# A change to a kernel

A Trainium2 kernel in raw Bass. Each change is traced through the code before it is run; then its result is given, and at the end why.

## The inputs

From the reference program:

~~~python
D_MODEL = 1024
BATCH = 1
SEQ = 256
DEPTH = 2
CHUNK = 64
N_MEM = 256
EPS = 1e-6
MEM_HEADS = 4
MEM_HEAD_DIM = 64
MEM_WIDTH = MEM_HEADS * MEM_HEAD_DIM
MAIN_WIDTH = D_MODEL - MEM_WIDTH
GLA_HEADS = 4
GLA_KEY_WIDTH = MAIN_WIDTH // 2
GLA_DK = GLA_KEY_WIDTH // GLA_HEADS
GLA_DV = MAIN_WIDTH // GLA_HEADS
GLA_GATE_RANK = 16
GLA_GATE_TAU = 16.0
FOX_HEADS = 12
FOX_HEAD_DIM = MAIN_WIDTH // FOX_HEADS
FOX_QBLOCK = 128
D_FF = 2816
N_EXPERTS = 8
TOP_K = 2
N_A_LAYERS = DEPTH // 2
N_B_LAYERS = DEPTH - N_A_LAYERS
N_DENSE = (DEPTH + 1) // 2
N_MOE = DEPTH // 2
A_IN_WIDTH = 2 * GLA_KEY_WIDTH + 2 * MAIN_WIDTH + GLA_GATE_RANK + MEM_WIDTH
B_IN_WIDTH = MAIN_WIDTH + MEM_WIDTH
KV_WIDTH = 2 * MAIN_WIDTH + FOX_HEADS
kernel_name = 'hybrid_gla_fox_yoco_moe_encoder'
_drawn_inputs = setup_inputs
def setup_inputs(seed: int = 0) -> dict:
    key = jax.random.key(seed)
    ks = jax.random.split(key, 24)
    f32 = jnp.float32
    def nrm(k, shape, fan_in):
        return jax.random.normal(k, shape, f32) * (fan_in ** -0.5)
    def gain(k, shape):
        return 1.0 + 0.02 * jax.random.normal(k, shape, f32)
    return {
        'x': jax.random.normal(ks[0], (BATCH, SEQ, D_MODEL), f32),
        'mem': jax.random.normal(ks[1], (BATCH, N_MEM, D_MODEL), f32),
        'norm_mix': gain(ks[2], (DEPTH, D_MODEL)),
        'norm_mem': gain(ks[3], (DEPTH, D_MODEL)),
        'norm_ffn': gain(ks[4], (DEPTH, D_MODEL)),
        'norm_kv': gain(ks[5], (D_MODEL,)),
        'norm_final': gain(ks[6], (D_MODEL,)),
        'w_in_a': nrm(ks[7], (N_A_LAYERS, D_MODEL, A_IN_WIDTH), D_MODEL),
        'w_gla_gate2': nrm(ks[8], (N_A_LAYERS, GLA_GATE_RANK, GLA_KEY_WIDTH), GLA_GATE_RANK),
        'b_gla_gate2': 0.01 * jax.random.normal(ks[9], (N_A_LAYERS, GLA_KEY_WIDTH), f32),
        'gla_onorm': gain(ks[10], (N_A_LAYERS, GLA_DV)),
        'w_in_b': nrm(ks[11], (N_B_LAYERS, D_MODEL, B_IN_WIDTH), D_MODEL),
        'w_kv': nrm(ks[12], (D_MODEL, KV_WIDTH), D_MODEL),
        'b_forget': 3.0 + 0.5 * jax.random.normal(ks[13], (FOX_HEADS,), f32),
        'w_mem_kv': nrm(ks[14], (DEPTH, D_MODEL, 2 * MEM_WIDTH), D_MODEL),
        'w_out': nrm(ks[15], (DEPTH, MAIN_WIDTH + MEM_WIDTH, D_MODEL), MAIN_WIDTH + MEM_WIDTH),
        'w_ff_gate': nrm(ks[16], (N_DENSE, D_MODEL, D_FF), D_MODEL),
        'w_ff_up': nrm(ks[17], (N_DENSE, D_MODEL, D_FF), D_MODEL),
        'w_ff_down': nrm(ks[18], (N_DENSE, D_FF, D_MODEL), D_FF),
        'w_router': nrm(ks[19], (N_MOE, D_MODEL, N_EXPERTS), D_MODEL),
        'w_moe_gate': nrm(ks[20], (N_MOE, N_EXPERTS, D_MODEL, D_FF), D_MODEL),
        'w_moe_up': nrm(ks[21], (N_MOE, N_EXPERTS, D_MODEL, D_FF), D_MODEL),
        'w_moe_down': nrm(ks[22], (N_MOE, N_EXPERTS, D_FF, D_MODEL), D_FF),
    }
def setup_inputs(seed=0):
    import zlib
    import numpy as np
    out = dict(_drawn_inputs(seed))
    spreads = {}
    factors = {'norm_mem': 3.531,
     'norm_kv': 3.634,
     'norm_final': 20.676,
     'b_gla_gate2': 13.149,
     'gla_onorm': 3.046,
     'norm_ffn': 2.976}
    for name, (base, spread) in spreads.items():
        noise = np.random.default_rng([zlib.crc32(name.encode()), seed]).standard_normal(out[name].shape)
        drawn = base * np.exp(spread * noise) if base else spread * noise
        out[name] = __import__('jax').numpy.asarray(drawn.astype(out[name].dtype))
    for name, factor in factors.items():
        out[name] = (out[name] * factor).astype(out[name].dtype)
    return out
~~~

## The kernel

This version passes the check below. Parts that the changes do not touch are left out, as marked.

~~~python
import concourse.bass as bass
from concourse import mybir
from contextlib import ExitStack
import numpy as np
F32 = mybir.dt.float32
F32R = mybir.dt.float32r
I32 = mybir.dt.int32
U32 = mybir.dt.uint32
ALU = mybir.AluOpType
ACT = mybir.ActivationFunctionType
AX = mybir.AxisListType.X
P = 128
D = 1024
KC = D // P
S = 256
# ... lines 16 to 26 left out
FC = 256
NF = DFF // FC
NE = 8
CAP = 128
UNIT = 4096
DOWN = 2048
NBODY = 2 * NF
TURNS = NE // 2
GU_SLOTS = (0, 1, 2) * 6 + (0, 1, 0, 2)
GU_PARTS, D_PARTS = 4, 2
NEG = -1e30
def constant_columns():
    at, cols = {}, 0
    for name, n in (("ident", P), ("tri16", P), ("tri", P), ("ones", P), ("levels", LEVELS * P),
                    ("causal", 3 * P), ("slots", 2 * P), ("earlier", NE * NE), ("mhalf", 8)):
        at[name] = (cols, n)
        cols += n
    return at, cols
def constant_table():
    at, cols = constant_columns()
    c = np.zeros((P, cols), np.float32)
# ... lines 48 to 65 left out
def early_jobs():
# ... lines 67 to 80 left out
    names = [f"TK{i}" for i in range(4)] + ["FG", "FK0", "FK1", "FK2", "CC"]
    names += ["FV00", "FV10", "FV01", "FV11", "FQ0", "FQ1", "FQ2", "MQ1"]
# ... lines 83 to 95 left out
        for fc in range(NF):
# ... lines 97 to 101 left out
def program(nc, a, table, out):
    at, ncols = constant_columns()
    ctx = ExitStack()
    with ctx:
# ... lines 106 to 109 left out
        def sem(name):
            if name not in sems:
                sems[name] = ctx.enter_context(nc.semaphore(name))
            return sems[name]
        X, CONST, SMALLS, ROW = 0, 2048, 4096, 4736
        XS, MIXED, HT, EXTRA = 5760, 7808, 9856, 11904
        RAW, SPLIT = 16104, 16104 + 4 * UNIT
# ... lines 117 to 125 left out
        raw = place("raw", RAW, 4 * UNIT).rearrange("p (s n) -> p s n", s=4)
        raw_down = raw[:, 3, :].rearrange("p (s n) -> p s n", s=2)
        arena = place("arena", SPLIT, 4 * UNIT + 2 * DOWN)
        gu_hi, gu_lo = ([place(f"gu_{n_}{i}", SPLIT + (2 * i + j) * UNIT, UNIT, F32R) for i in range(2)]
# ... lines 130 to 134 left out
        over = place("over", SMALLS + 616, 2, I32)
# ... lines 136 to 196 left out
        e_sg, e_h = place("expert_silu", at_, FC), place("expert_h", at_ + FC, FC)
# ... lines 198 to 205 left out
        square = {n: w(2) for n in ("x", "mem", "ffn0", "kv", "ffn1", "final")}
# ... lines 207 to 226 left out
        per, e_fill = [0] * 8, {}
# ... lines 228 to 231 left out
        for k in range(2):
# ... lines 233 to 237 left out
            fills = [n + TURNS * m_ for n, m_ in zip(fills, per)]
# ... lines 239 to 244 left out
        def filled(eng, name):
            b, n = fill[name]
            eng.wait_ge(sem(f"bank{b}_full"), n)
# ... lines 248 to 258 left out
        def e_count(T, u, name, less=0):
            (k, t_), turns = T, 0
            if u < 0:
                u, turns = u + 2, 1
            b, i = e_fill[u, name]
            i += start[k][b] - turns * per[b] - less
            assert i > 0
            return b, t_ * per[b] + i
        def count_filled(eng, count):
            eng.wait_ge(sem(f"bank{count[0]}_full"), count[1])
        def count_read(eng, count):
            eng.wait_ge(sem(f"bank{count[0]}_read"), count[1])
        def e_filled(eng, T, u, name):
            count_filled(eng, e_count(T, u, name))
        def e_read(eng, T, u, name):
            count_read(eng, e_count(T, u, name))
        def e_free(eng, T, u, name):
            count_read(eng, e_count(T, u, name, less=1))
        def e_bank(name):
            return psum[e_fill[0, name][0]]
        def e_full_sem(name):
            return sem(f"bank{e_fill[0, name][0]}_full")
        def e_read_sem(name):
            return sem(f"bank{e_fill[0, name][0]}_read")
        def chunk_done(eng, T, j):
            u, fc = divmod(j, NF)
            if fc == NF - 1:
                e_filled(eng, T, u, "D1")
            else:
                n = T[1] + TURNS * T[0]
                eng.wait_ge(sem("expert_chunks"), n * (2 * (NF - 1)) + ((NF - 1) * u + fc + 1))
        def chunk_no(n, j):
            return n * NBODY + (NF + j)
        def cols(wt, lo, hi):
            return wt.rearrange("(p c) n -> p c n", c=KC)[:, :, lo:hi]
        w_in_a, w_in_b = a["w_in_a"][0], a["w_in_b"][0]
        GLA_UNITS = [
            ("gates", 0, cols(w_in_a, 2304, 2576), "MQ"),
            ("q", 1, cols(w_in_a, 0, 384), "Q1"),
            ("k", 2, cols(w_in_a, 384, 768), "K1"),
            ("mem0", 3, cols(a["w_mem_kv"][0], 0, 512), "VM0"),
            ("v0", 1, cols(w_in_a, 768, 1152), "V10"),
            ("v1", 2, cols(w_in_a, 1152, 1536), "V11"),
            ("mem1", 0, cols(a["w_mem_kv"][1], 0, 512), "VM1"),
            ("r0", 3, cols(w_in_a, 1536, 1920), "R10"),
            ("r1", 1, cols(w_in_a, 1920, 2304), "R11"),
            ("out0a", 2, cols(a["w_out"][0], 0, 512), "WA1"),
# ... lines 306 to 322 stand in the diff
            arrived[name], unit_slot[name] = loaded[s_], s_
        for f_ in range(NF):
            loaded[DENSE_GU[f_]] += 32
            arrived[f"gu{f_}"] = loaded[DENSE_GU[f_]]
        for name, s_, _, _ in FOX_UNITS:
            loaded[s_] += 16
            arrived[name], unit_slot[name] = loaded[s_], s_
        DENSE_DOWN = [16 * (f_ // 2 + 1) for f_ in range(NF)]
        down_loaded = [16 * len(range(s_, NF, 2)) for s_ in range(2)]
        def weights(eng, name):
            s_ = unit_slot[name]
            eng.wait_ge(sem(f"raw{s_}_loaded"), arrived[name])
            src = next(u[2] for u in GLA_UNITS + FOX_UNITS if u[0] == name)
            return piece(raw[:, s_, :], 0, KC, src.shape[2])
        def piece(slot, lo, nc_, n):
            return slot[:, lo:lo + nc_ * n].rearrange("p (c n) -> p c n", c=nc_)
        def gu_arrived(eng, n, j):
            s_ = GU_SLOTS[j]
            eng.wait_ge(sem(f"raw{s_}_loaded"), n * (32 * GU_SLOTS.count(s_)) + (loaded[s_] + 32 * GU_SLOTS[:j + 1].count(s_)))
            return raw[:, s_, :]
        def dense_gu_arrived(eng, fc):
            eng.wait_ge(sem(f"raw{DENSE_GU[fc]}_loaded"), arrived[f"gu{fc}"])
        def down_arrived(eng, n, j):
            s_ = j % 2
            eng.wait_ge(sem(f"down{s_}_loaded"), n * (16 * NF) + (down_loaded[s_] + 16 * (j // 2 + 1)))
            return raw_down[:, s_, :]
        def fox_head_done(eng, h):
            if h % 4 == 3:
                filled(eng, f"FO{h // 4}")
            else:
                eng.wait_ge(sem("fox_heads"), 3 * (h // 4) + h % 4 + 1)
        SMALL = 16 * 16
        def overflow(eng, second_pass):
            eng.wait_ge(sem("overflow_known"), 1)
            most = eng.value_load(over[0:1, 0:1], min_val=0, max_val=S)
            with eng.If(most > CAP):
                second_pass()
        block = ctx.enter_context(nc.Block())
        @block.sync
        def _(sp):
            def unit(name, s_, src):
                n = src.shape[2]
                sp.dma_start(piece(raw[:, s_, :], 0, KC, n), src).then_inc(sem(f"raw{s_}_loaded"), 16)
            def gate_up(s_, wg, wu):
                for i, src in enumerate((wg, wu)):
# ... lines 368 to 373 stand in the diff
                    filled(sp, last[s_])
                unit(name, s_, src)
                last[s_] = job
            wg, wu, wd = a["w_ff_gate"][0], a["w_ff_up"][0], a["w_ff_down"][0]
            for f_ in range(NF):
                s_ = DENSE_GU[f_]
                if f_ < 3:
                    filled(sp, last[s_])
# ... lines 382 to 392 stand in the diff
                    filled(sp, last[s_])
                elif s_ == 3:
                    sp.wait_ge(sem("down_split"), D_PARTS * NF)
                else:
                    was = max(f_ for f_ in range(NF) if DENSE_GU[f_] == s_)
                    sp.wait_ge(sem("gu_split"), GU_PARTS * (was + 1))
                unit(name, s_, src)
                last[s_] = job
            def expert_gate_up(e, j):
                lo = (j % NF) * FC
                gate_up(GU_SLOTS[j], *(a[wt][0, bass.ds(e, 1), :, lo:lo + FC].rearrange("a (p c) n -> (a p) c n", c=KC)
                                       for wt in ("w_moe_gate", "w_moe_up")))
            def expert_down(e, j):
# ... lines 406 to 433 stand in the diff
            experts(0)
            overflow(sp, lambda: experts(1))
            for b in range(TB):
                sp.wait_ge(sem("out_ready"), b + 1)
                sp.dma_start(out[0, b * P:(b + 1) * P, :], xs[:, b, :]).then_inc(sem("stored"), 16)
            sp.wait_ge(sem("stored"), 32)
        @block.scalar
        def _(act):
            act.dma_start(x[:, :, :], a["x"].rearrange("a (b p) d -> p (a b) d", p=P)).then_inc(sem("x_loaded"), 16)
            act.dma_start(mixed[:, :, :], a["mem"].rearrange("a (b p) d -> p (a b) d", p=P)).then_inc(sem("mem_loaded"), 16)
            def evacuate(name, outs_ins):
                filled(act, name)
                for o, i, sc in outs_ins:
                    last = nc.scalar.activation(o, i, ACT.Copy, scale=sc)
                last.then_inc(read_sem(name), 1)
            def split_high(src, dst, parts, done, which=None):
                n = src.shape[1] // parts
                for i in range(parts) if which is None else which:
                    nc.scalar.activation(dst[:, n * i:n * i + n], src[:, n * i:n * i + n], ACT.Copy).then_inc(sem(done), 1)
            for name, src in (("x", x), ("mem", mixed)):
                act.wait_ge(sem(f"{name}_loaded"), 16)
                for b in range(TB):
                    if name == "mem":
                        act.wait_ge(sem("squares_x"), b + 1)
                    nc.scalar.activation(prod[b], src[:, b, :], ACT.Square,
                                         accum_out=square[name][:, b:b + 1]).then_inc(sem(f"squares_{name}"), 1)
            act.wait_ge(sem("small_loaded"), SMALL)
            def two_chunks(name, dst, gain, i):
                return [(dst[:, 2 * i + j, :], bank(name)[:, 256 * j:256 * j + 256], gains[gain][:, 2 * i + j:2 * i + j + 1])
                        for j in range(2)]
            for i in (0, 2):
                evacuate(f"TX{i}", two_chunks(f"TX{i}", hT, "mix0", i))
            act.wait_ge(sem("gate_abs"), 1)
            nc.scalar.activation(ez, ez, ACT.Exp).then_inc(sem("gate_exp"), 1)
            act.wait_ge(sem("gate_exp"), 1)
            nc.scalar.activation(ez, ez, ACT.Ln, bias=1.0).then_inc(sem("gate_log"), 1)
            for i in range(2):
                evacuate(f"Q{i}", [(qT[0:DK, 512 * i:512 * i + 512], bank(f"Q{i}")[0:DK, :], DK ** -0.5)])
            for i in range(2):
                evacuate(f"K{i}", [(kT[0:DK, 512 * i:512 * i + 512], bank(f"K{i}")[0:DK, :], 1.0)])
            for i in (0, 2):
                evacuate(f"TM{i}", two_chunks(f"TM{i}", mT0, "mem0", i) + two_chunks(f"TM{i}", mT1, "mem1", i))
            def two_heads(name, dst, scale):
                src = bank(name)[:, :].rearrange("p (a s) -> p a s", a=2)
                return [(dst[0:64, j::2, :], src[64 * j:64 * j + 64], scale) for j in range(2)]
            evacuate("MQ", two_heads("MQ", mqT0, MD ** -0.5))
# ... lines 480 to 483 left out
            def softmax_mem(layer, name, i, first):
                b, j = divmod(i, 2)
                act.wait_ge(sem("mem_max"), first + i + 1)
                pmx, p_ = m_max[layer], (pm0, pm1)[layer]
                for h in range(2):
                    last = nc.scalar.activation(p_[:, b, 2 * j + h, :], bank(name)[:, 256 * h:256 * h + 256], ACT.Exp,
                                                bias=pmx[:, b, 2 * j + h:2 * j + h + 1],
                                                accum_out=m_sum[layer][:, 4 * b + 2 * j + h:4 * b + 2 * j + h + 1])
                last.then_inc(read_sem(name), 1)
            level_exp(0)
            evacuate("V00", [(val[:, 0, 0:384], bank("V00")[:, 0:384], 1.0)])
            level_exp(1)
            evacuate("V10", [(val[:, 1, 0:384], bank("V10")[:, 0:384], 1.0)])
            level_exp(2)
            level_exp(3)
            evacuate("VM1", [(vm1[:, :, :].rearrange("p b n -> p (b n)"), bank("VM1")[:, :], 1.0)])
            level_exp(4)
            softmax_mem(0, "SM0", 0, 0)
            softmax_mem(0, "SM1", 1, 0)
            level_exp(5)
            softmax_mem(0, "SM2", 2, 0)
            softmax_mem(0, "SM3", 3, 0)
            act.wait_ge(sem("decay_diff"), LEVELS + 1)
            nc.scalar.activation(decay[0:DK, :], bT[0:DK, :], ACT.Exp).then_inc(sem("decay_exp"), 1)
            act.wait_ge(sem("key_diff"), 1)
            nc.scalar.activation(bT[0:DK, :], bT[0:DK, :], ACT.Exp).then_inc(sem("key_exp"), 1)
            evacuate("KH0", [(khat[:, 0, :, :].rearrange("p h k -> p (h k)"), bank("KH0")[:, 0:384], 1.0)])
            evacuate("KH1", [(khat[:, 1, :, :].rearrange("p h k -> p (h k)"), bank("KH1")[:, 0:384], 1.0)])
            for i in range(2):
                for b in range(TB):
                    filled(act, f"R{b}{i}")
                    if b + i == 0:
                        read(act, "TM3")
                    nc.scalar.activation(mixed[:, b, 384 * i:384 * i + 384], bank(f"R{b}{i}")[:, 0:384],
                                         ACT.Silu).then_inc(read_sem(f"R{b}{i}"), 1)
            for i in (0, 2):
                evacuate(f"PM{i}", [(pmT0[:, i % 2, i // 2, :, :].rearrange("p h t -> p (h t)"), bank(f"PM{i}")[:, :], 1.0)])
            act.wait_ge(sem("key_prod"), 1)
            for b in range(TB):
                for i in range(2):
                    filled(act, f"O{b}{i}")
                    for h in range(2):
                        n = 4 * b + 2 * i + h
                        nc.scalar.activation(decay[:, 192 * (n % 4):192 * (n % 4) + 192], bank(f"O{b}{i}")[:, 192 * h:192 * h + 192],
                                             ACT.Square, accum_out=o_sq[:, n:n + 1]).then_inc(sem("o_squares"), 1)
                    if b == 0 and i == 1:
                        act.wait_ge(sem("o_squares"), 4)
            for i in (0, 2):
# ... lines 532 to 540 stand in the diff
                read(act, last)
                for b in range(TB):
                    nc.scalar.activation(xs[:, b, :], x[:, b, :], ACT.Square,
                                         accum_out=square[name][:, b:b + 1]).then_inc(sem(f"squares_{name}"), 1)
            x_squares("ffn0", "WB1")
            for i in range(4):
                filled(act, f"TF{i}")
                for o, src, gain in two_chunks(f"TF{i}", d_xT[0], "ffn0", i):
                    last = nc.scalar.activation(o, src, ACT.Copy, scale=gain)
                last.then_inc(sem("dense_x_high"), 1)
            def dense_gu_high(fc, which):
                if fc >= NF:
                    return
                if 0 in which:
                    dense_gu_arrived(act, fc)
                    if fc >= 2:
                        filled(act, f"G{fc - 2}_1")
                split_high(raw[:, DENSE_GU[fc], :], gu_hi[fc % 2], GU_PARTS, "gu_high", which)
            def dense_down_high(fc):
                if fc >= NF:
                    return
                act.wait_ge(sem(f"down{fc % 2}_loaded"), DENSE_DOWN[fc])
# ... lines 563 to 568 stand in the diff
                    if fc > 0:
                        read(act, f"G{fc - 1}_{b}")
                    nc.scalar.activation(d_sg[:, b, :], bank(f"G{fc}_{b}")[:, 0:FC], ACT.Silu).then_inc(sem("dense_silu"), 1)
                dense_gu_high(fc + 2, (0, 1))
                filled(act, f"T{fc}")
                if fc > 0:
                    act.wait_ge(sem("dense_chunks"), fc)
                nc.scalar.activation(d_hT[0][:, :, :].rearrange("p j t -> p (j t)"), bank(f"T{fc}")[:, :],
                                     ACT.Copy).then_inc(sem("dense_hT_high"), 1)
                dense_gu_high(fc + 2, (2, 3))
                dense_down_high(fc + 1)
            x_squares("kv", "Y3")
            for i in (0, 2):
                evacuate(f"TK{i}", two_chunks(f"TK{i}", hT, "kv", i) + two_chunks(f"TK{i}", hT2, "mix1", i))
            act.wait_ge(sem("forget_abs"), 1)
            nc.scalar.activation(fe, fe, ACT.Exp).then_inc(sem("forget_exp"), 1)
            act.wait_ge(sem("forget_exp"), 1)
            nc.scalar.activation(fe, fe, ACT.Ln, bias=1.0).then_inc(sem("forget_log"), 1)
            for i in range(3):
                evacuate(f"FK{i}", [(fkT[0:64, 4 * i + j:4 * i + j + 3:2, :],
                                     bank(f"FK{i}")[64 * j:64 * j + 64, :].rearrange("p (a s) -> p a s", a=2), 1.0) for j in range(2)])
            filled(act, "CC")
            nc.scalar.activation(negcT[0:FH, :], bank("CC")[0:FH, 0:256], ACT.Copy, scale=-1.0)
            nc.scalar.activation(cT[0:FH, :], bank("CC")[0:FH, 0:256], ACT.Copy).then_inc(read_sem("CC"), 1)
            read(act, "CC")
            act.wait_ge(sem("aug_set"), 2)
            act.dma_start(fkT[64:65, :, :], negcT[0:FH, :]).then_inc(sem("aug_loaded"), 16)
            act.dma_start(fqT[65:66, :, :], cT[0:FH, :]).then_inc(sem("aug_loaded"), 16)
            for b in range(TB):
                evacuate(f"FV{b}0", [(val[:, b, 0:384], bank(f"FV{b}0")[:, 0:384], 1.0)])
            for i in range(3):
                evacuate(f"FQ{i}", [(fqT[0:64, 4 * i + j:4 * i + j + 3:2, :],
                                     bank(f"FQ{i}")[64 * j:64 * j + 64, :].rearrange("p (a s) -> p a s", a=2), FD ** -0.5) for j in range(2)])
            evacuate("MQ1", two_heads("MQ1", mqT1, MD ** -0.5))
            for i in range(4):
                softmax_mem(1, f"N{i}", i, 4)
            act.wait_ge(sem("fox_max"), 1)
            for h in range(FH):
                for b in range(TB):
                    lo, hi = (0, 128) if b == 0 else (128, 384)
                    if h % 4 == 0 and b == 0 and h > 0:
                        act.wait_ge(sem("fox_max"), h // 4 + 1)
                    nc.scalar.activation(logits[:, h, lo:hi], logits[:, h, lo:hi], ACT.Exp, bias=f_max[:, 2 * h + b:2 * h + b + 1],
                                         accum_out=f_sum[:, 2 * h + b:2 * h + b + 1]).then_inc(sem("fox_exp"), 1)
            for i in (0, 2):
                evacuate(f"PN{i}", [(pmT1[:, i % 2, i // 2, :, :].rearrange("p h t -> p (h t)"), bank(f"PN{i}")[:, :], 1.0)])
            for h in range(0, FH, 2):
# ... lines 616 to 621 left out
            for j in range(2):
                split_high(gu_arrived(act, 0, j), gu_hi[j], GU_PARTS, "gu_high")
            split_high(down_arrived(act, 0, 0), down_hi, D_PARTS, "down_high")
# ... lines 625 to 632 left out
            def gu_high(n, T, j, which):
# ... lines 634 to 636 left out
                split_high(raw[:, GU_SLOTS[j], :], gu_hi[j % 2], GU_PARTS, "gu_high", which)
            def down_high(n, T, j):
                src = down_arrived(act, n, j)
                chunk_done(act, T, j - 1)
                split_high(src, down_hi, D_PARTS, "down_high")
# ... lines 642 to 646 left out
            def experts(k):
                def turn(t_, final):
                    T, n = (k, t_), t_ + TURNS * k
                    for j in range(NBODY):
                        u, fc = divmod(j, NF)
                        ahead2 = None if final and j + 2 >= NBODY else ((n, T, j + 2) if j + 2 < NBODY else (n + 1, (k, t_ + 1), j + 2 - NBODY))
                        ahead1 = None if final and j + 1 >= NBODY else ((n, T, j + 1) if j + 1 < NBODY else (n + 1, (k, t_ + 1), 0))
                        e_filled(act, T, u, f"G{fc}")
                        e_read(act, T, (j - 1) // NF, f"G{(j - 1) % NF}")
                        nc.scalar.activation(e_sg[0:CAP, :], e_bank(f"G{fc}")[0:CAP, 0:FC],
                                             ACT.Silu).then_inc(sem("expert_silu"), 1)
                        if ahead2:
                            gu_high(*ahead2, (0, 1))
# ... lines 660 to 667 left out
                        if ahead2:
                            gu_high(*ahead2, (2, 3))
# ... lines 670 to 678 left out
                if k > 0:
                    for j in range(2):
                        gu_high(TURNS * k, (k, 0), j, range(GU_PARTS))
                    down_high(TURNS * k, (k, 0), 0)
                tokens(around[k]["GH0"], around[k]["GH1"])
                with act.Fori(0, TURNS - 1) as t_:
                    turn(t_, False)
                turn(TURNS - 1, True)
# ... lines 687 to 689 left out
            for b in range(TB):
                nc.scalar.activation(xs[:, b, :], x[:, b, :], ACT.Square,
                                     accum_out=square["final"][:, b:b + 1]).then_inc(sem("squares_final"), 1)
        @block.gpsimd
        def _(pool):
# ... lines 695 to 703 left out
            loads += [(w2[0:RANK, :], a["w_gla_gate2"][0]), (w2[RANK:RANK + 1, :], a["b_gla_gate2"]),
                      (wf, cols(a["w_kv"], 1536, 1548)), (wr, cols(a["w_router"][0], 0, NE)),
# ... lines 706 to 712 left out
            for name in ("x", "mem", "gla", "ffn0", "kv", "ffn1", "final"):
# ... lines 714 to 721 left out
        def _(dve):
# ... lines 723 to 727 left out
            def evacuate(name, outs_ins):
                filled(dve, name)
# ... lines 730 to 774 left out
            def level_prod(n):
# ... lines 776 to 780 left out
                if n >= 2:
                    filled(dve, f"L{n - 2}_1")
# ... lines 783 to 786 left out
            def level_mask(n):
                for b in range(TB):
                    filled(dve, f"L{n}_{b}")
# ... lines 790 to 798 left out
            def mem_max(layer, name, i):
                b, j = divmod(i, 2)
                filled(dve, name)
# ... lines 802 to 837 left out
            filled(dve, "L4_1")
            nc.vector.tensor_tensor(prod[0][0:DK, :], decay[0:DK, :], qT[0:DK, :], ALU.mult).then_inc(sem("query_prod"), 1)
            dve.wait_ge(sem("key_exp"), 1)
            filled(dve, "L5_1")
            nc.vector.tensor_tensor(prod[1][0:DK, :], bT[0:DK, :], kT[0:DK, :], ALU.mult).then_inc(sem("key_prod"), 1)
            for c in range(3):
                for i in range(2):
                    name = f"U{c}_{i}"
                    filled(dve, name)
                    if c == 0:
                        ins = nc.vector.tensor_copy(state[0:DK, 0, 2 * i:2 * i + 2, :].rearrange("k h v -> k (h v)"),
                                                    bank(name)[0:DK, 0:384])
                        if i == 0:
                            dve.wait_ge(sem("key_prod"), 1)
                    else:
                        for j in range(2):
                            h = 2 * i + j
                            ins = nc.vector.scalar_tensor_tensor(
                                state[0:DK, c, h, :], state[0:DK, c - 1, h, :], alast[0:DK, 4 * h + c:4 * h + c + 1],
                                bank(name)[0:DK, 192 * j:192 * j + 192], ALU.mult, ALU.add)
                    ins.then_inc(read_sem(name), 1)
                read(dve, f"U{c}_1")
            def memory_values(layer, name, scores):
                read(dve, scores)
                link(nc.vector.reciprocal(m_inv[layer], m_sum[layer]))
                filled(dve, name)
                inv = m_inv[layer].rearrange("p (b h) -> p b h", b=TB)
                for b in range(TB):
                    last = nc.vector.tensor_tensor(
                        mixed[:, b, MAIN:D].rearrange("p (h n) -> p h n", h=MH),
                        bank(name)[:, 256 * b:256 * b + 256].rearrange("p (h n) -> p h n", h=MH),
                        inv[:, b, :].unsqueeze(2).to_broadcast([P, MH, MD]), ALU.mult)
                last.then_inc(read_sem(name), 1)
            for i in (1, 3):
                evacuate(f"PM{i}", [(pmT0[:, i % 2, i // 2, :, :].rearrange("p h t -> p (h t)"), bank(f"PM{i}")[:, :], None)])
            memory_values(0, "MV", "SM3")
            dve.wait_ge(sem("o_squares"), 8)
            nc.vector.tensor_scalar(o_mean, o_sq, 1.0 / DV, EPS, ALU.mult, ALU.add).then_inc(sem("mean_gla"), 1)
            dve.wait_ge(sem("rstd_gla"), 1)
            read(dve, "R11")
            for b in range(TB):
                for i in range(2):
                    for h in (2 * i, 2 * i + 1):
                        part = mixed[:, b, DV * h:DV * (h + 1)]
                        last = nc.vector.scalar_tensor_tensor(part, bank(f"O{b}{i}")[:, DV * (h % 2):DV * (h % 2) + DV],
                                                              o_rstd[:, 4 * b + h:4 * b + h + 1], part, ALU.mult, ALU.mult)
                    last.then_inc(read_sem(f"O{b}{i}"), 1)
            for i in (1, 3):
                evacuate(f"TO{i}", two_chunks(f"TO{i}", hT, "onorm", i))
            def split_low(src, hi_, lo_, parts, what, count, which=None):
                n = src.shape[1] // parts
                for i in range(parts) if which is None else which:
                    at_ = slice(n * i, n * i + n)
                    dve.wait_ge(sem(f"{what}_high"), count + (i + 1))
# ... lines 892 to 899 stand in the diff
                part = x[:, b, 512 * half:512 * half + 512]
                nc.vector.tensor_tensor(part, part, bank(name)[:, :], ALU.add).then_inc(read_sem(name), 1)
            for n_, half in (("WA", 0), ("WB", 1)):
                for b in range(TB):
                    add_to_stream(f"{n_}{b}", b, half)
            read(dve, "WB1")
            normed("ffn0", x, xs, "ffn0_ready")
            for i in range(4):
                filled(dve, f"TF{i}")
                dve.wait_ge(sem("dense_x_high"), i + 1)
                for (lo_, src, gain), (hi_, _, _) in zip(two_chunks(f"TF{i}", d_xT[1], "ffn0", i), two_chunks(f"TF{i}", d_xT[0], "ffn0", i)):
                    last = nc.vector.scalar_tensor_tensor(lo_, src, gain, hi_.bitcast(F32), ALU.mult, ALU.subtract)
                last.then_inc(read_sem(f"TF{i}"), 1)
# ... lines 913 to 918 stand in the diff
                for b in range(TB):
                    dve.wait_ge(sem("dense_silu"), TB * fc + b + 1)
                    nc.vector.tensor_tensor(d_h[:, b, :], d_sg[:, b, :], bank(f"G{fc}_{b}")[:, FC:2 * FC],
                                            ALU.mult).then_inc(read_sem(f"G{fc}_{b}"), 1)
                dense_gu_low(fc + 2, (0, 1))
                dve.wait_ge(sem("dense_hT_high"), fc + 1)
                nc.vector.tensor_tensor(d_hT[1][:, :, :].rearrange("p j t -> p (j t)"), bank(f"T{fc}")[:, :],
                                        d_hT[0][:, :, :].rearrange("p j t -> p (j t)").bitcast(F32),
                                        ALU.subtract).then_inc(read_sem(f"T{fc}"), 1)
                dense_gu_low(fc + 2, (2, 3))
                if fc + 1 < NF:
                    split_low(raw_down[:, (fc + 1) % 2, :], down_hi, down_lo, D_PARTS, "down", D_PARTS * (fc + 1))
            for b in range(TB):
                for half in range(2):
                    add_to_stream(f"Y{2 * b + half}", b, half)
            read(dve, "Y3")
            normed("kv", x, xs, "kv_ready")
            for t_ in (fqT, fkT):
                nc.vector.memset(t_[64:66, :, :], 1.0).then_inc(sem("aug_set"), 1)
            for i in (1, 3):
                evacuate(f"TK{i}", two_chunks(f"TK{i}", hT, "kv", i) + two_chunks(f"TK{i}", hT2, "mix1", i))
            filled(dve, "FG")
            fzb = fz.rearrange("p (b h) -> p b h", b=TB)
            nc.vector.tensor_tensor(fzb, bank("FG")[:, 0:24].rearrange("p (b h) -> p b h", b=TB),
                                    bf.unsqueeze(1).to_broadcast([P, TB, FH]), ALU.add).then_inc(read_sem("FG"), 1)
            read(dve, "FG")
            nc.vector.scalar_tensor_tensor(fe, fz, -1.0, fz, ALU.mult, ALU.min).then_inc(sem("forget_abs"), 1)
            flat = fl.rearrange("p b h -> p (b h)")
            link(nc.vector.tensor_scalar(flat, fz, 0.0, None, ALU.min))
            dve.wait_ge(sem("forget_log"), 1)
            nc.vector.tensor_tensor(flat, flat, fe, ALU.subtract).then_inc(sem("log_forget"), 1)
            for b in range(TB):
                evacuate(f"FV{b}1", [(val[:, b, 384:768], bank(f"FV{b}1")[:, 0:384], None)])
            for i in range(4):
                mem_max(1, f"N{i}", i)
            fm = f_max.rearrange("p (h b) -> p h b", b=TB)
            for h in range(FH):
                filled(dve, f"S{h}")
                nc.vector.tensor_tensor(logits[:, h, :], bank(f"S{h}")[:, 0:384], const("causal"),
                                        ALU.add).then_inc(read_sem(f"S{h}"), 1)
                if h % 4 == 3:
                    read(dve, f"S{h}")
                    g_ = slice(h - 3, h + 1)
                    nc.vector.reduce_max(fm[:, g_, 0], logits[:, g_, 0:128], AX)
                    link(nc.vector.reduce_max(fm[:, g_, 1], logits[:, g_, 128:384], AX))
                    part = f_max[:, 2 * (h - 3):2 * (h + 1)]
                    nc.vector.tensor_scalar(part, part, -1.0, None, ALU.mult).then_inc(sem("fox_max"), 1)
# ... lines 966 to 969 left out
            def fox_values(g_):
                filled(dve, f"FO{g_}")
# ... lines 972 to 990 left out
            for j in range(2):
                split_low(raw[:, GU_SLOTS[j], :], gu_hi[j], gu_lo[j], GU_PARTS, "gu", GU_PARTS * (NF + j))
            split_low(raw_down[:, 0, :], down_hi, down_lo, D_PARTS, "down", D_PARTS * NF)
# ... lines 994 to 1009 left out
            filled(dve, "RL")
# ... lines 1011 to 1032 left out
            filled(dve, "POS")
# ... lines 1034 to 1037 left out
            filled(dve, "CNT")
# ... lines 1039 to 1058 left out
            def experts(k):
                def turn(t_, final):
                    T, n = (k, t_), t_ + TURNS * k
                    for j in range(NBODY):
                        u, fc = divmod(j, NF)
                        ahead2 = None if final and j + 2 >= NBODY else ((n, j + 2) if j + 2 < NBODY else (n + 1, j + 2 - NBODY))
                        ahead1 = None if final and j + 1 >= NBODY else ((n, j + 1) if j + 1 < NBODY else (n + 1, 0))
                        def gu_low(which):
                            if ahead2:
                                m_, i = ahead2
                                split_low(raw[:, GU_SLOTS[i], :], gu_hi[i % 2], gu_lo[i % 2], GU_PARTS, "gu",
                                          chunk_no(m_, i) * GU_PARTS, which)
                        dve.wait_ge(sem("expert_silu"), n * NBODY + (j + 1))
                        e_filled(dve, T, (j - 1) // NF, f"T{(j - 1) % NF}")
                        nc.vector.tensor_tensor(e_h[0:CAP, :], e_sg[0:CAP, :], e_bank(f"G{fc}")[0:CAP, FC:2 * FC],
# ... lines 1074 to 1078 left out
                        dve.wait_ge(sem("hT_high"), n * NBODY + (j + 1))
# ... lines 1080 to 1094 left out
                        if ahead1:
                            m_, i = ahead1
                            split_low(raw_down[:, i % 2, :], down_hi, down_lo, D_PARTS, "down", chunk_no(m_, i) * D_PARTS)
                if k == 0:
                    filled(dve, "TR3")
# ... lines 1100 to 1107 left out
                if k > 0:
                    for j in range(2):
                        split_low(raw[:, GU_SLOTS[j], :], gu_hi[j], gu_lo[j], GU_PARTS, "gu", chunk_no(TURNS * k, j) * GU_PARTS)
                    split_low(raw_down[:, 0, :], down_hi, down_lo, D_PARTS, "down", chunk_no(TURNS * k, 0) * D_PARTS)
                tokens(around[k]["GL0"], around[k]["GL1"])
                with dve.Fori(0, TURNS - 1) as t_:
                    turn(t_, False)
                turn(TURNS - 1, True)
                e_read(dve, (k, TURNS - 1), 1, "SC3")
# ... lines 1117 to 1122 left out
            nc.vector.tensor_scalar(mean["final"], square["final"], 1.0 / D, EPS, ALU.mult, ALU.add).then_inc(sem("mean_final"), 1)
            dve.wait_ge(sem("rstd_final"), 1)
            for b in range(TB):
                nc.vector.scalar_tensor_tensor(xs[:, b, :], x[:, b, :], rstd["final"][:, b:b + 1], gain_row,
                                               ALU.mult, ALU.mult).then_inc(sem("out_ready"), 1)
        @block.tensor
        def _(pe):
# ... lines 1130 to 1299 left out
            def three(o, lhs, rhs, first, last_):
                mm(o, lhs[0], rhs[0], start=first, stop=False)
                mm(o, lhs[0], rhs[1], start=False, stop=False)
                return mm(o, lhs[1], rhs[0], start=False, stop=last_)
            gate_up = [[t_.rearrange("p (a c n) -> p c a n", a=2, c=KC) for t_ in pair] for pair in zip(gu_hi, gu_lo)]
            down_w = [t_.rearrange("p (j n) -> p j n", j=2) for t_ in (down_hi, down_lo)]
            def dense_up(fc, b):
                pe.wait_ge(sem("gu_split"), GU_PARTS * (fc + 1))
# ... lines 1308 to 1315 left out
            for fc in range(NF):
# ... lines 1317 to 1327 left out
                pe.wait_ge(sem("down_split"), D_PARTS * (fc + 1))
# ... lines 1329 to 1355 left out
            head_pairs("FK", ("fk0", "fk1"), hT)
# ... lines 1357 to 1365 left out
            head_pairs("FQ", ("fq0", "fq1"), hT2)
            columns_by("MQ1", hT2, weights(pe, "fmq"), [0, P], P)
            read(pe, "MQ1"), read(pe, "KM1"), read(pe, "VM1")
# ... lines 1369 to 1371 left out
            read(pe, "FQ2"), read(pe, "FK2")
# ... lines 1373 to 1445 left out
            def experts(k):
                def turn(t_):
                    T, n = (k, t_), t_ + TURNS * k
                    def up(u, fc, chunks):
                        j = NF * u + fc
                        if 0 in chunks:
                            pe.wait_ge(sem("gu_split"), (chunk_no(n, j) + 1) * GU_PARTS)
# ... lines 1453 to 1458 left out
                    for u in range(2):
# ... lines 1460 to 1471 left out
                        for fc in range(NF):
# ... lines 1473 to 1485 left out
                            pe.wait_ge(sem("down_split"), (chunk_no(n, NF * u + fc) + 1) * D_PARTS)
# ... lines 1487 to 1500 left out
                with pe.Fori(0, TURNS) as t_:
                    turn(t_)
                e_read(pe, (k, TURNS - 1), 1, "D0"), e_read(pe, (k, TURNS - 1), 1, "D1")
# ... lines 1504 to 1506 left out
_INS = ["x", "mem", "norm_mix", "norm_mem", "norm_ffn", "norm_kv", "norm_final", "w_in_a", "w_gla_gate2", "b_gla_gate2",
        "gla_onorm", "w_in_b", "w_kv", "b_forget", "w_mem_kv", "w_out", "w_ff_gate", "w_ff_up", "w_ff_down", "w_router",
# ... lines 1509 to 1523 left out
~~~

## The check

Each version is built for the chip and then run in the instruction-level simulator with its race detector on. The run must end, and the outputs must be finite and agree with the reference within bounds. A version can fail by a data race, a semaphore race, a deadlock, NaN or inf, wrong values, a read of memory that it has not written, or a refusal by the build. The simulator fills memory that was never written with NaN and refuses most reads of bytes that still belong to an earlier tile.

## Change 1, to the kernel above

~~~diff
--- before.py
+++ after.py
@@ -306,17 +306,17 @@
             ("out0b", 0, cols(a["w_out"][0], 512, 1024), "WB1"),
         ]
         FOX_UNITS = [
-            ("fk0", 2, cols(a["w_kv"], 0, 384), "FK1"),
-            ("fk1", 0, cols(a["w_kv"], 384, 768), "FK2"),
-            ("fv0", 1, cols(a["w_kv"], 768, 1152), "FV10"),
+            ("fk0", 0, cols(a["w_kv"], 0, 384), "FK1"),
+            ("fk1", 1, cols(a["w_kv"], 384, 768), "FK2"),
+            ("fv0", 2, cols(a["w_kv"], 768, 1152), "FV10"),
             ("fv1", 3, cols(a["w_kv"], 1152, 1536), "FV11"),
-            ("fq0", 2, cols(w_in_b, 0, 384), "FQ1"),
-            ("fq1", 0, cols(w_in_b, 384, 768), "FQ2"),
-            ("fmq", 1, cols(w_in_b, 768, 1024), "MQ1"),
+            ("fq0", 0, cols(w_in_b, 0, 384), "FQ1"),
+            ("fq1", 1, cols(w_in_b, 384, 768), "FQ2"),
+            ("fmq", 2, cols(w_in_b, 768, 1024), "MQ1"),
             ("out1a", 3, cols(a["w_out"][1], 0, 512), "XA1"),
             ("out1b", 2, cols(a["w_out"][1], 512, 1024), "XB1"),
         ]
-        DENSE_GU = [(2 + f_) % 3 for f_ in range(NF)]
+        DENSE_GU = [(1 + f_) % 3 for f_ in range(NF)]
         arrived, unit_slot, loaded = {}, {}, [0] * 4
         for name, s_, _, _ in GLA_UNITS:
             loaded[s_] += 16
@@ -368,6 +368,9 @@
                     sp.dma_start(piece(raw[:, s_, :], 2048 * i, KC, FC), src).then_inc(sem(f"raw{s_}_loaded"), 16)
             def down(s_, wd):
                 sp.dma_start(raw_down[:, s_, :].rearrange("p (j n) -> p j n", j=2), wd).then_inc(sem(f"down{s_}_loaded"), 16)
+            LAG = 2
+            def dense_downs(f_):
+                return {0: [0], 1: [], 2: [], NF - 1: [NF - 3, NF - 2, NF - 1]}.get(f_, [f_ - LAG])
             last = {}
             for name, s_, src, job in GLA_UNITS:
                 if s_ in last:
@@ -382,11 +385,12 @@
                 else:
                     sp.wait_ge(sem("gu_split"), GU_PARTS * (f_ - 2))
                 gate_up(s_, cols(wg, f_ * FC, (f_ + 1) * FC), cols(wu, f_ * FC, (f_ + 1) * FC))
-                if f_ == 0:
-                    filled(sp, last[3])
-                elif f_ >= 2:
-                    sp.wait_ge(sem("down_split"), D_PARTS * (f_ - 1))
-                down(f_ % 2, wd[f_ * FC:(f_ + 1) * FC, :].rearrange("(p j) n -> p j n", j=2))
+                for i in dense_downs(f_):
+                    if i == 0:
+                        filled(sp, last[3])
+                    elif i >= 2:
+                        sp.wait_ge(sem("down_split"), D_PARTS * (i - 1))
+                    down(i % 2, wd[i * FC:(i + 1) * FC, :].rearrange("(p j) n -> p j n", j=2))
             last = {}
             for name, s_, src, job in FOX_UNITS:
                 if s_ in last:
@@ -406,28 +410,42 @@
                 lo = (j % NF) * FC
                 down(j % 2, a["w_moe_down"][0, bass.ds(e, 1), lo:lo + FC, :].rearrange("a (p j) n -> (a p) j n", j=2))
             AHEAD = 3
-            def chunk(n, t_, j, first):
-                s_, e = GU_SLOTS[j], t_ * 2 + j // NF
+            def load_gate_up(n, t_, j, first):
+                s_ = GU_SLOTS[j]
                 if not first:
                     was = max(i for i in range(j - NBODY, j) if GU_SLOTS[i] == s_)
                     sp.wait_ge(sem("gu_split"), (chunk_no(n, was) + 1) * GU_PARTS)
-                elif j < 3:
+                else:
                     filled(sp, last[s_])
-                expert_gate_up(e, j)
+                expert_gate_up(t_ * 2 + j // NF, j)
+            def load_down(n, t_, j, first=False):
                 if not first or j >= 2:
                     sp.wait_ge(sem("down_split"), (chunk_no(n, j - 2) + 1) * D_PARTS)
                 elif j == 0:
                     filled(sp, last[3])
-                expert_down(e, j)
+                expert_down(t_ * 2 + j // NF, j)
             def experts(k):
-                for j in range(AHEAD):
-                    chunk(TURNS * k, 0, j, k == 0)
+                n = TURNS * k
+                load_gate_up(n, 0, 0, k == 0)
+                load_down(n, 0, 0, k == 0)
+                load_gate_up(n, 0, 1, k == 0)
+                load_gate_up(n, 0, 2, k == 0)
                 def turn(t_, final):
+                    n = t_ + TURNS * k
                     for j in range(AHEAD, NBODY):
-                        chunk(t_ + TURNS * k, t_, j, False)
-                    if not final:
+                        load_down(n, t_, j - LAG)
+                        load_gate_up(n, t_, j, False)
+                    if final:
+                        for j in range(NBODY - LAG, NBODY):
+                            load_down(n, t_, j)
+                    else:
+                        following = t_ + (TURNS * k + 1), t_ + 1
                         for j in range(AHEAD):
-                            chunk(t_ + (TURNS * k + 1), t_ + 1, j, False)
+                            if j < LAG:
+                                load_down(n, t_, NBODY - LAG + j)
+                            else:
+                                load_down(*following, j - LAG)
+                            load_gate_up(*following, j, False)
                 with sp.Fori(0, TURNS - 1) as t_:
                     turn(t_, False)
                 turn(TURNS - 1, True)
@@ -532,9 +550,8 @@
                 evacuate(f"TO{i}", two_chunks(f"TO{i}", hT, "onorm", i))
             act.wait_ge(sem("o_squares"), 8)
             read(act, "O11"), read(act, "MV")
-            for fc in range(2):
-                dense_gu_arrived(act, fc)
-                split_high(raw[:, DENSE_GU[fc], :], gu_hi[fc], GU_PARTS, "gu_high")
+            dense_gu_arrived(act, 0)
+            split_high(raw[:, DENSE_GU[0], :], gu_hi[0], GU_PARTS, "gu_high")
             act.wait_ge(sem("down0_loaded"), DENSE_DOWN[0])
             split_high(raw_down[:, 0, :], down_hi, D_PARTS, "down_high")
             def x_squares(name, last):
@@ -563,6 +580,7 @@
                 if fc > 0:
                     act.wait_ge(sem("dense_chunks"), fc)
                 split_high(raw_down[:, fc % 2, :], down_hi, D_PARTS, "down_high")
+            dense_gu_high(1, range(GU_PARTS))
             for fc in range(NF):
                 for b in range(TB):
                     filled(act, f"G{fc}_{b}")
@@ -892,8 +910,7 @@
                     nc.vector.tensor_tensor(lo_[:, at_], src[:, at_], hi_[:, at_].bitcast(F32),
                                             ALU.subtract).then_inc(sem(f"{what}_split"), 1)
             read(dve, "O11"), read(dve, "MV")
-            for fc in range(2):
-                split_low(raw[:, DENSE_GU[fc], :], gu_hi[fc], gu_lo[fc], GU_PARTS, "gu", GU_PARTS * fc)
+            split_low(raw[:, DENSE_GU[0], :], gu_hi[0], gu_lo[0], GU_PARTS, "gu", 0)
             split_low(raw_down[:, 0, :], down_hi, down_lo, D_PARTS, "down", 0)
             def add_to_stream(name, b, half):
                 filled(dve, name)
@@ -913,6 +930,7 @@
             def dense_gu_low(fc, which):
                 if fc < NF:
                     split_low(raw[:, DENSE_GU[fc], :], gu_hi[fc % 2], gu_lo[fc % 2], GU_PARTS, "gu", GU_PARTS * fc, which)
+            dense_gu_low(1, range(GU_PARTS))
             for fc in range(NF):
                 if fc > 0:
                     filled(dve, f"T{fc - 1}")
~~~

### Trace

**Step 1. The diff, hunk by hunk.**
- FOX_UNITS: fk0, fk1, fv0, fq0, fq1, fmq move to raw slots 0, 1, 2, 0, 1, 2. out1a stays in 3 and out1b in 2. `DENSE_GU` becomes 1, 2, 0, 1, ….
- SP: adds `LAG = 2` and `dense_downs`.
- SP dense loop: down loads are issued in another order; waits on `down_split`.
- SP experts: `chunk` is split into `load_gate_up` and `load_down`; touches raw slots 0 to 2, both halves of slot 3, `gu_split`, `down_split`.
- ACT: the early high split covers only chunk 0; chunk 1 moves to just before the dense loop (`gu_hi[1]`, `gu_high`).
- DVE: the same for the low split (`gu_lo[1]`, `gu_split`).

Constants: NF = 2816/256 = 11, NBODY = 22, GU_PARTS = 4, D_PARTS = 2.

**Step 2. FOX slots: is each free when overwritten?** The last dense users are f=8 in slot 0, f=9 in slot 1, f=10 in slot 2. The retained code computes `was` from `DENSE_GU`, so fk0 waits for `gu_split` ≥ 36, fk1 for ≥ 40, fv0 for ≥ 44, and fv1 for `down_split` ≥ 22. Then fq0 waits for FK1, fq1 for FK2, fmq for FV10, out1a for FV11, out1b for MQ1. Each is the job that the overwritten unit names as its last. `arrived` and `unit_slot` are computed from the same lists, so PE's `weights` follows. MQ1 comes before the out1 jobs in PE's order and needs only fmq, already issued, so out1b's later release makes no cycle.

**Step 3. Dense gate/up slots.** After GLA, `last` is 0: WB1, 1: R11, 2: WA1, 3: R10. f=0 goes to slot 1 after R11, f=1 to slot 2 after WA1, f=2 to slot 0 after WB1. f=3 returns to slot 1 and waits for `gu_split` ≥ 4, chunk 0 split; f=4 in slot 2 waits for ≥ 8; f=10 in slot 2 waits for ≥ 32, chunk 7, its previous user. `arrived[f"gu{f_}"]` adds 32 per chunk, for the two DMAs of 16. By the Trainium skill's DMA page, two DMAs sharing a semaphore are only known to have landed at the full count; each wait here is for the full sum, and no later load of that slot is in flight, since it waits for the split.

**Step 4. Dense down loads: is every chunk loaded once and in order?** f=0 gives [0]; f=1 and 2 give none; f=3 gives [1]; f=6 gives [4]; f=9 gives [7]; f=10 gives [8, 9, 10]. All of 0 to 10 appear, ascending, so `DENSE_DOWN` holds. Chunk 0 waits for R10. Chunk 1 has no wait of its own, but the same sequencer passed the R10 wait before it. Chunk 2 waits for `down_split` ≥ 2, chunk 8 for ≥ 14 (chunk 6), chunk 10 for ≥ 18 (chunk 8): same half each time.

**Step 5. Can SP and the dense consumers block each other?** At trip fc ACT wants gate/up fc+2, then down fc+1. SP issues down fc+1 after gate/up fc+3, which needs chunk fc split, done at trip fc-2 or before the loop. Trip 0: down 1 follows gate/up 3, needing `gu_split` ≥ 4, given by the early split. Trip 1: down 2 follows gate/up 4, needing ≥ 8, given by the new `dense_gu_low(1, …)`. Trip 7: down 8 follows gate/up 10, needing 32, reached at trip 5. Trip 9: down 10 needs down chunk 8, split at trip 7. No cycle.

**Step 6. The moved chunk-1 split.** Does its new place lose a wait or starve PE? The waits in front of the old one, `read(act, "O11"), read(act, "MV")` and DVE's pair, remain earlier on the same queues. `0 in which` is true for `range(4)`, so ACT waits for arrival; `fc >= 2` is false. DVE's `dense_gu_low(1, …)` waits for `gu_high` ≥ 5 to 8 and raises `gu_split` to 8, the value `dense_up(1, b)` needs. ACT's increments still run chunk 0, 1, 2. The DMA needs WA1 filled, which needs TO evacuated, before either split. The early ACT split now waits for slot 1 only, after R11. Both new calls precede the `for fc` loops and need no G bank, so PE is not held. The writes of `gu_hi[1]` and `gu_lo[1]` come only later than before; PE first reads them behind the count of 8.

**Step 7. Expert prologue, k = 0.** `last` is 0: FQ1, 1: FQ2, 2: XB1, 3: XA1. gate/up 0 waits for FQ1, down 0 for XA1, gate/up 1 for FQ2, gate/up 2 for XB1. FQ1 ends the use of fq0 and FQ2 that of fq1. Consumers take gate/up 0, gate/up 1, down 0, all issued before the XB1 wait. Down 1 then comes with `first=False`: threshold (chunk_no(0, -1)+1)·2 = 22, met by the dense part. Does that alone protect out1a in slot 3? No, but the XA1 wait came earlier on the same queue and covers both halves.

**Step 8. Expert body.** j=3 issues down 1 and gate/up 3 (`was` = 0). j=12 issues down 10 and gate/up 12 (`was` = 9). j=20, slot 0, has `was` = 18; j=21, slot 2, has `was` = 17. A non-final tail issues down 20, next 0, down 21, next 1, next down 0, next 2. `was` for next 0, 1, 2 is -2, -3, -1, that is chunks 20, 19, 21 of slots 0, 1, 2. Next down 0 waits for index -2, chunk 20, the same half. The following turn begins with down 1, waiting for chunk 21. The final turn ends with down 20 and 21. Each half gets 11 loads per turn, as `n * (16 * NF)` expects.

**Step 9. Liveness there.** Consumer trip j needs gate/up j+2 then down j+1, exactly the supply order. Gate/up 20 needs split 18, made at trip 16, which needs only down 17 before continuing. Next 0 needs split 20 from trip 18; next down 0 needs down split 20 from trip 19. Trip 21 wants next 1 and next down 0, both supplied; the next trip 0 wants next 2 and down 1, supplied too. For k=1 the prologue waits for chunks 20, 19 and 21 of n=3, all split in the final turn.

**Step 10. Expert indices and names.** `load_down(n, t_, …)` for 20 and 21 keeps the old `t_`, so expert `t_*2+1`; `following` carries `t_+1` for both loads. `LAG` is defined ahead of all uses, and no removed name (`chunk`) remains in the printed lines.

**Step 11. Unseen lines.** Most of the placements in lines 117 to 196 are left out, so whether anything else aliases raw slot 1, now reloaded sooner, is not shown.

**Step 12. Weighing.** The riskiest accesses are the down 1 load of the first expert, closed by `filled(sp, last[3])` before it, and the late chunk-1 split, closed by `gu_split` ≥ 8. Nothing printed leads to a fault; the forecast is a pass.

Verdict before the run: it passes the check (chance of passing: 90 in 100).

### Result

The version passed the check.

## Why change 1 passed

A near version failed with a data race:

~~~text
RaceCondition: Single-core race (core 0)
WRITE(raw_57) without proper synchronization with prior op WRITE(raw_57) that updates down1_loaded to 16, but this WRITE only waited on down1_loaded >= 0. Both are SDMA packets (numbered per (queue, engine) ring, over the whole run, in the order their producers registered them): prior is packets on HWDGE queue of SP (qSPDynamicHW) engines 0,1,2,3,4,5,6,7,8,9,10,11,12,13,14,15 (#18 on engine 0); current is packets on HWDGE queue of SP (qSPDynamicHW) engines 0,1,2,3,4,5,6,7,8,9,10,11,12,13,14,15 (#21 on engine 0): same ring (engine 0), but no packet from #18 up to (not including) #21 carries DMB [cut]
[cut]
~~~

From that version to this one:

~~~diff
--- before.py
+++ after.py
@@ -371,5 +371,5 @@
             LAG = 2
             def dense_downs(f_):
-                return {0: [0], 1: [], 2: [1]}.get(f_, [f_ - LAG] + [f_ - 1, f_] * (f_ == NF - 1))
+                return {0: [0], 1: [], 2: [], NF - 1: [NF - 3, NF - 2, NF - 1]}.get(f_, [f_ - LAG])
             last = {}
             for name, s_, src, job in GLA_UNITS:
~~~

The delicate place is the new order of the dense down loads. In `for i in dense_downs(f_)`, `i == 0` waits for R10 and `i >= 2` waits for `down_split`, but `i == 1` waits for nothing. Its half of slot 3 is protected by the earlier R10 wait on the same sequencer, which covers a single load.

The passing table, `{0: [0], 1: [], 2: [], NF - 1: [NF - 3, NF - 2, NF - 1]}` with default `[f_ - LAG]`, yields chunks 0 to 10 once each, ascending. Chunk 1 is issued only at f=3.

The near version had `2: [1]` and left f=3 to the default, which gives [1] again. Both loads write `raw_down` half 1, with only gate/up 3 between them. The message fits: the prior write updates `down1_loaded` to 16 and the later one had waited on `>= 0`. Two gate/up DMAs between them likely account for packets #18 and #21.

The deciding rule is on the Trainium skill's DMA page and in the message: one ring or queue does not order two DMAs' writes, so the later one needs a wait that covers the earlier one's completion. Chunks 2 to 10 have it, because `down_split` ≥ 2(i-1) implies that chunk i-2, the half's previous user, landed and was split.

The trace in hindsight. The forecast was right. Step 4 decided it: it ran `dense_downs` by hand, found every chunk from 0 to 10 listed once and ascending, and noted that chunk 1 has no wait of its own and stands behind the R10 wait. The near version breaks exactly that single listing. Step 5 closes the supply order, with thresholds 4, 8 and 32 recounted. Steps 7 to 9 do the same for the experts. Step 11 rested on the left-out placements; the pass shows no fault from them in the simulator, and a chip was not run.

To carry over. When a change replaces a fixed load order by a table with a default, list the loads for every trip, special cases next to the default included, and check that each comes once. Look hardest at a load whose index takes no wait branch.
